# A change to a kernel

A Trainium2 kernel in Tile for eight cores. Each change is traced through the code before it is run; then its result is given, and at the end why.

## The inputs

From the reference program:

~~~python
D_MODEL = 1024
BATCH = 1
SEQ = 1024
DEPTH = 1
GDN_HEADS = 8
GDN_DK = 128
GDN_DV = 128
GDN_CONV = 4
GDN_CHUNK = 64
MLA_HEADS = 8
MLA_Q_RANK = 384
MLA_KV_RANK = 256
MLA_NOPE = 128
MLA_ROPE = 64
MLA_V = 128
ROPE_THETA = 10000.0
Q_BLOCK = 128
D_FF = 2816
FFN_CONV = 3
EPS = 1e-6
SPLIT_SIZES = (
    3 * GDN_HEADS * GDN_DK if GDN_DK == GDN_DV else 2 * GDN_HEADS * GDN_DK + GDN_HEADS * GDN_DV,
    GDN_HEADS * GDN_DV,
    GDN_HEADS,
    GDN_HEADS,
    MLA_Q_RANK,
    MLA_KV_RANK,
    MLA_ROPE,
    D_MODEL,
    D_MODEL,
)
D_IN = sum(SPLIT_SIZES)
kernel_name = "hybrid_gdn_mla_convffn_block"
_drawn_inputs = setup_float32
def setup_float32(seed: int = 0) -> dict:
    key = jax.random.key(0)
    ks = jax.random.split(key, 24)
    L, D = DEPTH, D_MODEL
    nrm = lambda k, shape, fan: jax.random.normal(k, shape, jnp.float32) * (fan ** -0.5)
    gain = lambda k, n: 1.0 + 0.05 * jax.random.normal(k, (L, n), jnp.float32)
    a_log = jnp.log(jax.random.uniform(ks[3], (L, GDN_HEADS), jnp.float32, 1.0, 16.0))
    dt = jnp.exp(jax.random.uniform(ks[4], (L, GDN_HEADS), jnp.float32, math.log(1e-3), math.log(1e-1)))
    dt_bias = dt + jnp.log(-jnp.expm1(-dt))
    return {
        "x": jax.random.normal(ks[0], (BATCH, SEQ, D), jnp.float32),
        "norm_mix_g": gain(ks[1], D),
        "w_in": nrm(ks[2], (L, D, D_IN), D),
        "conv_qkv_w": nrm(ks[5], (L, GDN_CONV, SPLIT_SIZES[0]), GDN_CONV),
        "gdn_a_log": a_log,
        "gdn_dt_bias": dt_bias,
        "gdn_norm_g": gain(ks[6], GDN_DV),
        "mla_q_norm_g": gain(ks[7], MLA_Q_RANK),
        "w_uq": nrm(ks[8], (L, MLA_Q_RANK, MLA_HEADS * (MLA_NOPE + MLA_ROPE)), MLA_Q_RANK),
        "mla_kv_norm_g": gain(ks[9], MLA_KV_RANK),
        "w_ukv": nrm(ks[10], (L, MLA_KV_RANK, MLA_HEADS * (MLA_NOPE + MLA_V)), MLA_KV_RANK),
        "w_o_gdn": nrm(ks[11], (L, GDN_HEADS * GDN_DV, D), GDN_HEADS * GDN_DV),
        "w_o_mla": nrm(ks[12], (L, MLA_HEADS * MLA_V, D), MLA_HEADS * MLA_V),
        "w_out": nrm(ks[13], (L, D, D), D),
        "norm_ffn_g": gain(ks[14], D),
        "w_up": nrm(ks[15], (L, D, 2 * D_FF), D),
        "conv_ffn_w": nrm(ks[16], (L, FFN_CONV, 2 * D_FF), FFN_CONV),
        "w_down": nrm(ks[17], (L, D_FF, D), D_FF),
        "norm_final_g": 1.0 + 0.05 * jax.random.normal(ks[18], (D,), jnp.float32),
    }
def setup_float32(seed=0):
    import zlib
    import numpy as np
    out = dict(_drawn_inputs(seed))
    spreads = {}
    factors = {'gdn_norm_g': 14.728, 'mla_q_norm_g': 8.0, 'mla_kv_norm_g': 8.0, 'norm_ffn_g': 5.809}
    for name, (base, spread) in spreads.items():
        noise = np.random.default_rng([zlib.crc32(name.encode()), seed]).standard_normal(out[name].shape)
        drawn = base * np.exp(spread * noise) if base else spread * noise
        out[name] = __import__('jax').numpy.asarray(drawn.astype(out[name].dtype))
    for name, factor in factors.items():
        out[name] = (out[name] * factor).astype(out[name].dtype)
    return out
def setup_inputs():
    return {k: jnp.asarray(v).astype(jnp.bfloat16) for k, v in setup_float32(0).items()}
~~~

## The kernel

This version passes the check below. Parts that the changes do not touch are left out, as marked.

~~~python
from contextlib import ExitStack
import numpy as np
import ml_dtypes
from concourse import mybir
import concourse.bass as bass
BF = mybir.dt.bfloat16
F = mybir.dt.float32
H = mybir.dt.float16
A = mybir.AluOpType
ACT = mybir.ActivationFunctionType
AX = mybir.AxisListType
GROUPS = [list(range(8))]
ALL = ("core_a", "core_b", "hbm")
NEG = -1.0e30
def input_shard_spec():
    return {
        "w_uq": (None, None, ALL),
        "w_ukv": (None, None, ALL),
        "gdn_a_log": (None, ALL),
        "gdn_dt_bias": (None, ALL),
    }
def _tables():
    p = np.arange(128)
    J, I = p[:, None], p[None, :]
    ident = (J == I).astype(np.float32)
# ... lines 26 to 36 left out
    cb = np.concatenate([ident, mask_u, mask_q] + levels + [rope], 1).astype(ml_dtypes.bfloat16)
# ... lines 38 to 40 left out
    tri = (J <= I).astype(np.float32)
    return cb, rows, tri
def kernel(tc, ins, outs):
    nc = tc.nc
    pid = nc.partition_id()
    cb_np, rows_np, tri_np = _tables()
    cb_d = nc.inline_tensor(cb_np, name="cb_tab")
    rows_d = nc.inline_tensor(rows_np, name="rows_tab")
    tri_d = nc.inline_tensor(tri_np, name="tri_tab")
    x = ins["x"][0]
    w_in = ins["w_in"][0]
    SC = float((128 + 64) ** -0.5)
    with tc.sbuf_pool(name="cst", bufs=1) as C, tc.sbuf_pool(name="ring", bufs=6) as WR, \
# ... lines 54 to 57 left out
        E = phase0.enter_context(tc.sbuf_pool(name="early", bufs=1))
        phase = ExitStack()
        PX = phase.enter_context(tc.sbuf_pool(name="phx", bufs=1))
        phase1 = ExitStack()
        P1 = phase1.enter_context(tc.sbuf_pool(name="pha", bufs=1))
        def xs(name, dt=BF):
            return PX.tile([128, 1024], dt, name=name, tag="xs", bufs=9)
        def psa(dt=F):
            return PA.tile([128, 1024], dt, name="psa", tag="psa")
        def psb(dt=F):
            n = 512 if dt == F else 1024
            return PB.tile([128, n], dt, name="psb", tag="psb")
        def bc(ap, n):
            return ap.unsqueeze(2).to_broadcast([ap.shape[0], ap.shape[1], n])
        def bm(ap, n):
            return ap.unsqueeze(1).to_broadcast([ap.shape[0], n, ap.shape[1]])
        def v3(ap, n=128):
            return ap.rearrange("p (a b) -> p a b", b=n)
        def nosync(inst, other):
            tc.add_manual_dep(inst.ins, other.ins.name, mybir.DependencyInfo(
                mybir.DependencyClass.NoSync, mybir.DependencyReason.DATA), reason="issue order")
        def sync_on(inst, other):
            tc.add_manual_dep(inst.ins, other.ins.name, mybir.DependencyInfo(
                mybir.DependencyClass.Sync, mybir.DependencyReason.DATA), reason="after")
        nc.scalar.preload_act_table_set("natural_log_exp_and_others")
        cb = C.tile([128, cb_np.shape[1]], BF, name="cb")
        NR = 8 + 8 + 3 + 2 + 1 + 12
        rowp = C.tile([NR, 128], BF, name="rowp")
        rowf = C.tile([44, 3, 128], BF, name="rowf")
        hd = C.tile([128, 2], BF, name="hd")
        xo = W.tile([128, 1024], BF, name="xo")
        xh = W.tile([2, 1024], BF, name="xh")
        xt = [xs("x%d" % t) for t in range(8)]
        rtab = C.tile([128, 66], F, name="rtab")
        tri = C.tile([128, 128], F, name="tri")
        nc.sync.dma_start(out=xo[:], in_=x[bass.ds(pid * 128, 128), :])
        nc.sync.dma_start(out=xh[:], in_=x[bass.ds(((pid + 7) % 8) * 128 + 126, 2), :])
        nc.scalar.dma_start(out=cb[:, 0:128], in_=cb_d[:, 0:128])
        for a0, a1, nm, eng in ((0, 8, "norm_mix_g", nc.scalar), (8, 16, "norm_ffn_g", nc.gpsimd), (16, 19, "mla_q_norm_g", nc.gpsimd),
                                (19, 21, "mla_kv_norm_g", nc.gpsimd), (21, 22, "gdn_norm_g", nc.gpsimd)):
            eng.dma_start(out=rowp[a0:a1, :], in_=ins[nm][0].rearrange("(k p) -> k p", p=128))
        for c in range(3):
            nc.scalar.dma_start(out=rowp[22 + 4 * c:26 + 4 * c, :],
                                in_=ins["conv_qkv_w"][0][:, bass.ds(pid * 128 + c * 1024, 128)])
        for t in range(8):
            nc.sync.dma_start(out=xt[t][:], in_=x[t * 128:(t + 1) * 128, :])
        wct = PX.tile([128, 8, 768], BF, name="wct", tag="wcs", bufs=1)
        wc = wct[:, :, 0:720]
        wc_dma = nc.sync.dma_start(out=wc, in_=w_in[:, 4096:4816].rearrange("(k p) c -> p k c", p=128))
        nc.sync.dma_start(out=hd[:, 0:1], in_=ins["gdn_a_log"][:, :].to_broadcast([128, 1]))
        nc.sync.dma_start(out=hd[:, 1:2], in_=ins["gdn_dt_bias"][:, :].to_broadcast([128, 1]))
        nc.sync.dma_start(out=tri[:], in_=tri_d[:, :])
        nc.sync.dma_start(out=rtab[:], in_=rows_d[bass.ds(pid * 128, 128), :])
        wq = P1.tile([128, 4, 8, 128], BF, name="wq")
        for c in (1, 0, 2, 3):
            nc.sync.dma_start(out=wq[:, c], in_=w_in[:, bass.ds(pid * 128 + c * 1024, 128)].rearrange("(k p) c -> p k c", p=128))
        nc.sync.dma_start(out=cb[:, 128:], in_=cb_d[:, 128:])
        wuq = W.tile([128, 3, 192], BF, name="wuq")
        nc.sync.dma_start(out=wuq[:], in_=ins["w_uq"][0].rearrange("(k p) c -> p k c", p=128))
        wukv = W.tile([128, 2, 256], BF, name="wukv")
        nc.sync.dma_start(out=wukv[:], in_=ins["w_ukv"][0].rearrange("(k p) c -> p k c", p=128))
        nc.sync.dma_start(out=rowf[:], in_=ins["conv_ffn_w"][0].rearrange("j (t p) -> t j p", p=128))
        ringdma = {}
        def ring(name):
            return WR.tile([128, 4, 1024], BF, name=name, tag="ring")
        def ring2(name, src):
            hs = []
            for i in range(2):
                t_ = ring(name + str(i))
                ringdma[name + str(i)] = nc.sync.dma_start(out=t_[:], in_=src[i * 512:(i + 1) * 512, :].rearrange("(k p) c -> p k c", p=128))
                hs.append(t_)
            return lambda k, c0, c1: hs[k // 4][:, k % 4, c0:c1]
        w_br = [None, None]
        w_br[0] = ring2("wbr0", w_in[:, 4816:4816 + 1024])
        w_oa = ring2("w_o_gdn", ins["w_o_gdn"][0])
        w_ob = ring2("w_o_mla", ins["w_o_mla"][0])
        w_ou = ring2("w_out", ins["w_out"][0])
        ident = cb[:, 0:128]
        identh = C.tile([128, 128], H, name="identh")
        nc.vector.tensor_copy(identh[:], ident)
        mask_u = cb[:, 128:256]
        mask_q = cb[:, 256:384]
        lev = [cb[:, 384 + l * 128:512 + l * 128] for l in range(7)]
        rope = cb[:, 384 + 896:384 + 896 + 1024]
        onesb = C.tile([128, 128], BF, name="onesb")
        nc.gpsimd.memset(onesb[:], 1.0)
        onesn = C.tile([128, 128], BF, name="onesn")
        nc.gpsimd.memset(onesn[:], 1.0 / 128)
        onesf = C.tile([128, 128], F, name="onesf")
        nc.gpsimd.memset(onesf[:], 1.0)
        cst = C.tile([128, 4], F, name="cst")
# ... lines 149 to 152 left out
        def newton(out, in_, scale, eps):
            sh = list(in_.shape)
            v = SM.tile(sh, F, name="nv", tag="nv%d" % sh[-1])
            y = SM.tile(sh, F, name="ny", tag="ny%d" % sh[-1])
            t = SM.tile(sh, F, name="nt", tag="nt%d" % sh[-1])
            nc.vector.tensor_scalar(v[:], in_, scale, eps, A.mult, A.add)
            nc.vector.tensor_scalar(y[:].bitcast(mybir.dt.int32), v[:].bitcast(mybir.dt.int32), -0.5, 1597463007.0, A.mult, A.add)
            for i in range(2):
                nc.vector.scalar_tensor_tensor(t[:], y[:], -0.5, y[:], A.mult, A.mult)
                nc.vector.tensor_tensor(t[:], t[:], v[:], A.mult)
                nc.vector.scalar_tensor_tensor(out if i == 1 else y[:], t[:], 1.5, y[:], A.add, A.mult)
        pcol_ps = psb(BF)
        nc.tensor.transpose(pcol_ps[:, 0:NR], rowp[:], ident[0:NR, 0:NR])
        pcol = C.tile([128, NR], F, name="pcol")
        nc.vector.tensor_copy(pcol[:], pcol_ps[:, 0:NR])
        g_mix, g_ffn, g_q, g_kv = pcol[:, 0:8], pcol[:, 8:16], pcol[:, 16:19], pcol[:, 19:21]
        g_gdn = pcol[:, 21:22]
        ssx = C.tile([128, 4], F, name="ssx")
        nc.gpsimd.memset(ssx[:], 1.0)
        rx2 = C.tile([128, 2], F, name="rx2")
        rx1 = C.tile([128, 1], F, name="rx1")
        rx = C.tile([128, 8, 1], F, name="rx")
        junk = xs("junk")
        nc.scalar.activation(junk[:, 0:512], xo[:, 0:512], ACT.Square, accum_out=ssx[:, 0:1])
        nc.vector.scalar_tensor_tensor(junk[:, 512:1024], xo[:, 512:1024], 1.0, xo[:, 512:1024], A.mult, A.mult, accum_out=ssx[:, 1:2])
        nc.vector.tensor_tensor(ssx[:, 0:1], ssx[:, 0:1], ssx[:, 1:2], A.add)
        newton(rx1[:], ssx[:, 0:1], 1.0 / 1024, 1e-6)
        with tc.collective(replica_groups=GROUPS, shared_outs=[rx[:]], sems=1) as cc:
            inc = cc.remote_dma_broadcast_einops(rx[:], rx1[:], remote_sem=cc.sems[0], repeat="R p f -> S p R f")
            cc.wait_inc(cc.sems[0], inc, acquire=[rx[:]])
        junk = xs("junk")
        nc.scalar.activation(junk[0:2, :], xh[:], ACT.Square, accum_out=ssx[0:2, 2:3])
        newton(rx2[0:2, 0:1], ssx[0:2, 2:3], 1.0 / 1024, 1e-6)
        dgx = P1.tile([128, 9, 128], H, name="dgx")
        dgh = P1.tile([2, 2], H, name="dgh")
        nc.vector.tensor_scalar(dgx[:, 8], ident, rx1[:, 0:1], None, A.mult)
        nc.vector.tensor_scalar(dgh[:], ident[0:2, 0:2], rx2[0:2, 0:1], None, A.mult)
        hT = P1.tile([128, 8, 1026], H, name="hT")
        nc.gpsimd.memset(hT[:, :, 0:2], 0.0)
        hTo = W.tile([128, 8, 130], H, name="hTo")
        for m0 in (0, 3, 6):
            nm_ = min(3, 8 - m0)
            ps = psb()
            for m in range(nm_):
                k = m0 + m
                nc.tensor.matmul(ps[:, m * 130:m * 130 + 2], xh[:, k * 128:(k + 1) * 128], dgh[:], start=True, stop=True)
                nc.tensor.matmul(ps[:, m * 130 + 2:(m + 1) * 130], xo[:, k * 128:(k + 1) * 128], dgx[:, 8], start=True, stop=True)
            nc.vector.tensor_tensor(hTo[:, m0:m0 + nm_], v3(ps[:, 0:nm_ * 130], 130), bc(g_mix[:, m0:m0 + nm_], 130), A.mult)
        diag = P1.tile([128, 12, 128], BF, name="diag")
        for c in range(3):
            for j in range(4):
                nc.gpsimd.tensor_scalar(diag[:, 4 * c + j], ident, pcol[:, 22 + 4 * c + j:23 + 4 * c + j], None, A.mult)
        for t in range(8):
            dgi = nc.vector.tensor_scalar(dgx[:, t], ident, rx[:, t], None, A.mult)
            if t == 0:
                sync_on(wc_dma, dgi)
        for g in range(2):
            for k in range(8):
                ps = psb()
                for q in range(4):
                    nc.tensor.matmul(ps[:, q * 128:(q + 1) * 128], xt[4 * g + q][:, k * 128:(k + 1) * 128], dgx[:, 4 * g + q], start=True, stop=True)
                dst = hT[:, k, 2 + g * 512:2 + (g + 1) * 512]
                if k % 2 == 0:
                    nc.scalar.activation(dst, ps[:, 0:512], ACT.Copy, scale=g_mix[:, k:k + 1])
                else:
                    nc.vector.tensor_scalar(dst, ps[:, 0:512], g_mix[:, k:k + 1], None, A.mult)
        pab = psb()
        for n in range(8):
            for k in range(8):
                nc.tensor.matmul(pab[:, n * 16:(n + 1) * 16], hT[:, k, 2 + n * 128:130 + n * 128], wc[:, k, 0:16], start=k == 0, stop=k == 7)
        ab = C.tile([128, 8, 16], F, name="ab")
        nc.vector.tensor_copy(ab[:], v3(pab[:, 0:128], 16))
        abh = C.tile([128, 2, 8], F, name="abh")
        nc.vector.tensor_copy(abh[:, 0].unsqueeze(2), ab[:, :, bass.ds(pid, 1)])
        nc.vector.tensor_copy(abh[:, 1].unsqueeze(2), ab[:, :, bass.ds(pid + 8, 1)])
        pq = psb()
        pkv = psb()
        for k in range(8):
            nc.tensor.matmul(pq[:, 0:384], hTo[:, k, 2:130], wc[:, k, 16:400], start=k == 0, stop=k == 7)
        for k in range(8):
            nc.tensor.matmul(pkv[:, 0:320], hTo[:, k, 2:130], wc[:, k, 400:720], start=k == 0, stop=k == 7)
        ssc = C.tile([128, 2], F, name="ssc")
        rc = C.tile([128, 2], F, name="rc")
        jc = xs("junk")
        nc.scalar.activation(jc[:, 0:384], pq[:, 0:384], ACT.Square, scale=float(384.0 ** -0.5), accum_out=ssc[:, 0:1])
        nc.scalar.activation(jc[:, 384:640], pkv[:, 0:256], ACT.Square, scale=1.0 / 16, accum_out=ssc[:, 1:2])
        newton(rc[:], ssc[:], 1.0, 1e-6)
# ... lines 240 to 242 left out
        kp = C.tile([128, 4, 32], F, name="kp")
# ... lines 244 to 255 left out
        cmy = W.tile([128, 768], H, name="cmy")
        nc.vector.tensor_tensor(v3(cmy[:, 0:640]), v3(pt[:, 0:640]), bc(pcol[:, 16:21], 128), A.mult)
        nc.vector.tensor_copy(cmy[:, 640:768], pt[:, 640:768])
        cT = W.tile([128, 8, 768], H, name="cT")
# ... lines 260 to 262 left out
        probe = C.tile([128, 1], H, name="probe")
# ... lines 264 to 267 left out
        hdf = C.tile([128, 2], F, name="hdf")
        nosync(nc.vector.tensor_copy(hdf[:], hd[:]), dgi)
        ea = C.tile([128, 1], F, name="ea")
        ea_i = nc.scalar.activation(ea[:], hdf[:, 0:1], ACT.Exp)
        xa = C.tile([128, 4, 8], F, name="xa")
# ... lines 273 to 275 left out
        nc.scalar.activation(xa[:, 2], xa[:, 1], ACT.Exp, scale=-1.0)
        lnops.append(nc.scalar.activation(xa[:, 2], xa[:, 2], ACT.Ln, bias=1.0))
        nc.vector.tensor_scalar(xa[:, 3], xa[:, 0], 0.0, None, A.max)
        nc.vector.tensor_tensor(xa[:, 3], xa[:, 3], xa[:, 2], A.add)
        glog = C.tile([128, 8], F, name="glog")
        nc.vector.tensor_scalar(glog[:], xa[:, 3], ea[:], -1.0, A.mult, A.mult)
        trig = E.tile([128, 8, 128], F, name="trig")
        nc.vector.tensor_tensor(trig[:], bm(tri[:], 8), bc(glog[:], 128), A.mult)
        pgc = psb()
        nc.tensor.matmul(pgc[:, 0:8], tri[:], glog[:], start=True, stop=True)
        gcol = C.tile([128, 8], F, name="gcol")
        nc.vector.tensor_copy(gcol[:], pgc[:, 0:8])
        ngc = C.tile([128, 8], F, name="ngc")
        nc.vector.tensor_scalar(ngc[:], gcol[:], -1.0, None, A.mult)
        pG = psa()
        for g in range(2):
            nc.tensor.matmul(pG[:, g * 512:(g + 1) * 512], onesf[:], trig[:].rearrange("p a b -> p (a b)")[:, g * 512:(g + 1) * 512], start=True, stop=True)
        egr = E.tile([128, 1024], BF, name="egr")
# ... lines 294 to 296 left out
        gl = C.tile([128, 8], F, name="gl")
        nc.vector.tensor_copy(gl[:].unsqueeze(2), v3(pG[:])[:, :, 127:128])
        dT = E.tile([128, 1024], BF, name="dT")
        for n in range(8):
            nc.scalar.activation(dT[:, n * 128:(n + 1) * 128], pG[:, n * 128:(n + 1) * 128], ACT.Exp, bias=ngc[:, n:n + 1])
        egl = C.tile([128, 8], F, name="egl")
        nc.scalar.activation(egl[:], gl[:], ACT.Exp)
        ecol = C.tile([128, 8], F, name="ecol")
        nc.scalar.activation(ecol[:], gcol[:], ACT.Exp)
        dcol = C.tile([128, 8], F, name="dcol")
        nc.vector.tensor_tensor(dcol[:], gl[:], gcol[:], A.subtract)
        nc.scalar.activation(dcol[:], dcol[:], ACT.Exp)
        act3 = {}
        beta = C.tile([128, 8], F, name="beta")
        def project(c, nm):
            zp = P1.tile([128, 1028], BF, name="zp" + nm, tag="zp", bufs=2)
            nc.gpsimd.memset(zp[:, 0:3], 0.0)
            pss2 = None if nm == "k" else psa()
            for g in range(2):
                ps = psb()[:] if nm == "k" else pss2[:, g * 512:(g + 1) * 512]
                for k in range(8):
                    nc.tensor.matmul(ps, wq[:, c, k], hT[:, k, 2 + g * 512:2 + (g + 1) * 512], start=k == 0, stop=k == 7)
                if g == 0:
                    nc.scalar.activation(zp[:, 3 + g * 512:3 + (g + 1) * 512], ps, ACT.Copy)
                else:
                    nc.vector.tensor_copy(zp[:, 3 + g * 512:3 + (g + 1) * 512], ps)
            pc = psa()
            for g in range(2):
                for j in range(4):
                    nc.tensor.matmul(pc[:, g * 512:(g + 1) * 512], diag[:, 4 * c + j], zp[:, g * 512 + j:g * 512 + j + 512], start=j == 0, stop=j == 3)
            th = P1.tile([128, 1024], BF, name="th", tag="th", bufs=2)
            ti = nc.scalar.activation(th[:], pc[:], ACT.Tanh, scale=0.5)
            for l_ in lnops:
                nosync(ti, l_)
            s2 = W.tile([128, 1040], BF, name="act_" + nm, tag="wa", bufs=4)[:, 0:1024]
            nc.vector.scalar_tensor_tensor(s2[:], th[:], 1.0, pc[:], A.add, A.mult)
            act3[nm] = s2
            if nm == "k":
                ti = nc.scalar.activation(beta[:], abh[:, 1], ACT.Tanh, scale=0.5)
                for l_ in lnops:
                    nosync(ti, l_)
                nc.vector.tensor_scalar(beta[:], beta[:], 0.5, 0.5, A.mult, A.add)
# ... lines 339 to 348 left out
        rk = C.tile([128, 8], F, name="rk")
# ... lines 350 to 352 left out
        rkb = C.tile([128, 3, 8], F, name="rkb")
# ... lines 354 to 368 left out
        U = xs("U")
        for g in range(2):
# ... lines 371 to 374 left out
            nc.vector.tensor_tensor(U[:, gs], ps[:], drk[:, gs], A.mult)
        def Uo_(l):
            uo = xs("Uo")
            (nc.vector if l < 2 else nc.gpsimd).tensor_tensor(v3(uo[:]), v3(U[:]), bm(lev[l], 8), A.mult)
            return uo
        Uo = [Uo_(0), Uo_(1)]
        T = [None, None]
        TT = [None, None]
        for g in range(2):
# ... lines 384 to 386 left out
            T[g] = PX.tile([128, 512], BF, name="T", tag="T", bufs=4)
            nc.vector.tensor_tensor(v3(T[g][:]), bm(ident, 4), v3(ps[:]), A.subtract)
            TT[g] = PX.tile([128, 512], BF, name="TT", tag="TT", bufs=4)
            nc.vector.tensor_tensor(v3(TT[g][:]), bm(ident, 4), v3(Uo[0][:, g * 512:(g + 1) * 512]), A.subtract)
        for l in range(1, 7):
            if l < 6:
                Uo.append(Uo_(l + 1))
            for g in range(2):
# ... lines 395 to 399 left out
                X = PX.tile([128, 512], BF, name="X", tag="X", bufs=3)
                nc.scalar.activation(X[:], ps[:], ACT.Copy, scale=-1.0)
                if l < 6:
# ... lines 403 to 407 left out
                    Tn = PX.tile([128, 512], BF, name="T", tag="T", bufs=4)
# ... lines 409 to 414 left out
                TTn = PX.tile([128, 512], BF, name="TT", tag="TT", bufs=4)
# ... lines 416 to 420 left out
        gg = W.tile([128, 1040], H, name="gg", tag="wa", bufs=4)[:, 0:1024]
        hg = C.tile([128, 1], F, name="hg")
        nc.vector.tensor_scalar(hg[:], g_gdn, 0.5, None, A.mult)
        ps = psa()
# ... lines 425 to 427 left out
        for g in range(2):
            gs = slice(g * 512, (g + 1) * 512)
            th = P1.tile([128, 512], H, name="thg", tag="thg", bufs=1)
# ... lines 431 to 434 left out
        phase1.close()
        S2 = phase1.enter_context(tc.sbuf_pool(name="phb", bufs=1, reuse_waits="tile"))
        rht = PX.tile([128, 8, 768], BF, name="rht", tag="wcs", bufs=1)
        vbk, kda, dq = rht[:, :, 0:256], rht[:, :, 256:512], rht[:, :, 512:768]
# ... lines 439 to 446 left out
        hb = C.tile([128, 8], F, name="hb")
# ... lines 448 to 460 left out
        qs = C.tile([128, 8], F, name="qs")
        nc.vector.tensor_copy(qs[:], pqs[:, 0:8])
        uw = S2.tile([128, 8, 256], BF, name="uw")
        PMT = S2.tile([128, 8, 256], BF, name="PMT")
# ... lines 465 to 484 left out
        S = [None]
        for n in range(7):
            ps = psb()
            nc.tensor.matmul(ps[:, 0:128], kda[:, n, 0:128], uw[:, n, 0:128], start=True, stop=n == 0)
            if n > 0:
                nc.tensor.matmul(ps[:, 0:128], PMT[:, n, 0:128], S[n][:], start=False, stop=True)
            sn = S2.tile([128, 128], BF, name="S", tag="S", bufs=8)
            nc.vector.tensor_copy(sn[:], ps[:, 0:128])
            S.append(sn)
        so_a = W.tile([128, 8, 130], H, name="so_a")
        so_b = W.tile([128, 8, 130], H, name="so_b")
        for so in (so_a, so_b):
            nc.gpsimd.memset(so[:, 0, 0:2], 0.0)
        for g in range(2):
            po = psb()
            for n in range(4 * g, 4 * g + 4):
                sl = slice((n % 4) * 128, (n % 4 + 1) * 128)
                if n > 0:
                    nc.tensor.matmul(po[:, sl], PMT[:, n, 128:256], S[n][:], start=True, stop=False)
                nc.tensor.matmul(po[:, sl], kda[:, n, 128:256], uw[:, n, 0:128], start=n == 0, stop=True)
            og = S2.tile([128, 512], BF, name="og", tag="og", bufs=2)
            nc.vector.tensor_tensor(og[:], po[:], gg[:, g * 512:(g + 1) * 512], A.mult)
            osq = S2.tile([128, 512], BF, name="osq", tag="osq", bufs=1)
            so_s = SM.tile([128, 4], F, name="so_s")
            for n in range(4):
                nc.scalar.activation(osq[:, n * 128:(n + 1) * 128], po[:, n * 128:(n + 1) * 128], ACT.Square, accum_out=so_s[:, n:n + 1])
            nc.vector.tensor_tensor(so_s[:], so_s[:], qs[:, 4 * g:4 * g + 4], A.add)
            ro = SM.tile([128, 4], F, name="ro")
            newton(ro[:], so_s[:], 1.0 / 128, 5.12e-10)
            pot = psb(H)
            on_ = S2.tile([128, 512], H, name="on_", tag="on_", bufs=1)
            for n in range(4):
                nc.vector.tensor_scalar(on_[:, n * 128:(n + 1) * 128], og[:, n * 128:(n + 1) * 128], ro[:, n:n + 1], None, A.mult)
                nc.tensor.transpose(pot[:, n * 128:(n + 1) * 128], on_[:, n * 128:(n + 1) * 128], identh)
            nc.vector.tensor_scalar(so_a[:, 4 * g:4 * g + 4, 2:130], v3(pot[:, 0:512]), hg[:], None, A.mult)
        nc.vector.tensor_copy(so_a[:, 1:8, 0:2], so_a[:, 0:7, 128:130])
        cfw = C.tile([128, 3, 44], F, name="cfw")
        for j in range(3):
            pf = psb(BF)
            nc.tensor.transpose(pf[:, 0:44], rowf[:, j], ident[0:44, 0:44])
            nc.vector.tensor_copy(cfw[:, j, 0:22], pf[:, 0:22])
            nc.vector.tensor_scalar(cfw[:, j, 22:44], pf[:, 22:44], 0.5, None, A.mult)
        sig = {}
        def branch(b):
            sg = W.tile([128, 8, 130], H, name="sig%d" % b)
            for m0 in (0, 6):
                ps = psa()
                nm_ = min(6, 8 - m0)
                for m in range(nm_):
                    o_ = (m // 3) * 512 + (m % 3) * 130
                    for k in range(8):
                        nc.tensor.matmul(ps[:, o_:o_ + 130], w_br[b](k, (m0 + m) * 128, (m0 + m + 1) * 128), hTo[:, k], start=k == 0, stop=k == 7)
                for b_ in range((nm_ + 2) // 3):
                    w_ = min(3, nm_ - 3 * b_)
                    ti = nc.scalar.activation(sg[:, m0 + 3 * b_:m0 + 3 * b_ + w_], v3(ps[:, b_ * 512:b_ * 512 + w_ * 130], 130), ACT.Tanh, scale=0.5)
                    for l_ in lnops:
                        nosync(ti, l_)
            nc.gpsimd.tensor_scalar(sg[:], sg[:], 0.5, 0.5, A.mult, A.add)
            sig[b] = sg
        branch(0)
        wsw = E.tile([128, 3, 128], BF, name="wsw")
# ... lines 546 to 548 left out
        qn = E.tile([128, 1024], H, name="qn")
        qp = E.tile([128, 1024], H, name="qp")
        kn = E.tile([128, 1024], H, name="kn")
        for nm, w_, r0, nj in (("kn", lambda j: wukv[:, j, 0:128], 3, 2), ("qn", lambda j: wuq[:, j, 0:128], 0, 3), ("qp", lambda j: wsw[:, j], 0, 3)):
# ... lines 553 to 560 left out
        vv = E.tile([128, 8, 128], BF, name="vv")
        ps = psa()
        for n in range(8):
            for j in range(2):
                nc.tensor.matmul(ps[:, n * 128:(n + 1) * 128], cT[:, n, (3 + j) * 128:(4 + j) * 128], wukv[:, j, 128:256], start=j == 0, stop=j == 1)
        nc.scalar.activation(vv[:], v3(ps[:]), ACT.Copy)
        wlate = []
        for k in range(8):
            t_ = xs("wlate%d" % k)
            nc.sync.dma_start(out=t_[:], in_=w_in[k * 128:(k + 1) * 128, 4816 + 1024:4816 + 2048])
            wlate.append(t_)
        w_br[1] = lambda k, c0, c1: wlate[k][:, c0:c1]
        mx = C.tile([128, 8, 4], F, name="mx")
        pob = None
        for i in range(8):
            nw = (i + 1) * 128
            ps = psa()
            isl = slice(i * 128, (i + 1) * 128)
            for c0 in range(0, nw, 512):
                c1 = min(nw, c0 + 512)
                last = c1 == nw
                nc.tensor.matmul(ps[:, c0:c1], qn[:, isl], kn[:, c0:c1], start=True, stop=False)
                nc.tensor.matmul(v3(ps[:, c0:c1]), qp[:, isl], cT[:, c0 // 128:c1 // 128, 640:768], start=False, stop=not last)
            nc.tensor.matmul(ps[:, isl], ident, mask_q, start=False, stop=True)
            nc.vector.tensor_reduce(mx[:, i, 0:1], ps[:, 0:nw], AX.X, A.max)
            nc.vector.tensor_scalar(mx[:, i, 1:2], mx[:, i, 0:1], -SC, None, A.mult)
            pi = S2.tile([128, 1024], BF, name="pi", tag="pi", bufs=2)
            nc.scalar.activation(pi[:, 0:nw], ps[:, 0:nw], ACT.Exp, scale=SC, bias=mx[:, i, 1:2], accum_out=mx[:, i, 2:3])
            nc.vector.reciprocal(mx[:, i, 3:4], mx[:, i, 2:3])
            dgr = S2.tile([128, 128], H, name="dgr", tag="dgr", bufs=2)
            nc.vector.tensor_scalar(dgr[:], ident, mx[:, i, 3:4], None, A.mult)
            pT = S2.tile([128, 1024], BF, name="pT", tag="pT", bufs=2)
            for c0 in range(0, nw, 512):
                c1 = min(nw, c0 + 512)
                pp = psb()
                for j in range(c0 // 128, c1 // 128):
                    nc.tensor.matmul(pp[:, j * 128 - c0:(j + 1) * 128 - c0], pi[:, j * 128:(j + 1) * 128], dgr[:], start=True, stop=True)
                if c0 == 0:
                    nc.scalar.activation(pT[:, c0:c1], pp[:, 0:c1 - c0], ACT.Copy)
                else:
                    nc.vector.tensor_copy(pT[:, c0:c1], pp[:, 0:c1 - c0])
            if i % 4 == 0:
                pob = psb()
            for j in range(i + 1):
                nc.tensor.matmul(pob[:, (i % 4) * 128:(i % 4 + 1) * 128], vv[:, j], pT[:, j * 128:(j + 1) * 128], start=j == 0, stop=j == i)
            if i % 4 == 3:
                nc.scalar.activation(so_b[:, i - 3:i + 1, 2:130], v3(pob[:]), ACT.Copy)
        nc.vector.tensor_copy(so_b[:, 1:8, 0:2], so_b[:, 0:7, 128:130])
        branch(1)
        rec = []
        waits = []
        for so, nm in ((so_a, "ao_a"), (so_b, "ao_b")):
            ao = W.tile([128, 8, 130], H, name=nm)
# ... lines 614 to 621 left out
        C2 = phase.enter_context(tc.sbuf_pool(name="phc2", bufs=1, reuse_waits="tile"))
        S2 = phase.enter_context(tc.sbuf_pool(name="phc3", bufs=1, reuse_waits="tile"))
        wd = []
        for gi in range(3):
            n = min(8, 22 - gi * 8)
            wd.append((C2 if gi < 2 else S2).tile([128, n, 1024], BF, name="wd%d" % gi))
        gfin = C2.tile([128, 1024], BF, name="gfin")
        mT = W.tile([128, 1040], H, name="mT", tag="wa", bufs=4)[:].rearrange("p (a b) -> p a b", b=130)
        yb = W.tile([128, 1040], H, name="yb", tag="wa", bufs=4)[:].rearrange("p (a b) -> p a b", b=130)
        first_ya = None
        for ph, (wt, ao) in enumerate(((w_oa, rec[0]), (w_ob, rec[1]))):
            for m0 in (0, 3, 6):
# ... lines 634 to 643 left out
                else:
                    tm = SM.tile([128, 3, 130], H, name="tm", bufs=2)
                    nc.vector.tensor_tensor(tm[:, 0:nm_], pv3, sig[1][:, m0:m0 + nm_], A.mult)
                    nc.vector.tensor_tensor(mT[:, m0:m0 + nm_], tm[:, 0:nm_], yb[:, m0:m0 + nm_], A.add)
        x2T = C1.tile([128, 8, 130], BF, name="x2T")
        x2g = C1.tile([128, 8, 130], BF, name="x2g")
        x2s = C1.tile([128, 8, 130], BF, name="x2s")
# ... lines 651 to 668 left out
        r2 = C.tile([128, 130], H, name="r2")
        newton(r2[:], pss[:, 0:130], 1.0 / 1024, 1e-6)
        nc.vector.tensor_tensor(r2[:, 0:2], r2[:, 0:2], rtab[:, 64:66], A.mult)
        h2 = C1.tile([128, 8, 130], H, name="h2")
        nc.vector.tensor_tensor(h2[:], x2g[:], bm(r2[:], 8), A.mult)
        gT = C1.tile([128, 22, 128], H, name="gT")
        pd = psa()
        wup = ins["w_up"][0]
        def load_wd(gi):
            n = min(8, 22 - gi * 8)
            return nc.sync.dma_start(out=wd[gi][:], in_=ins["w_down"][0][gi * 1024:gi * 1024 + n * 128, :].rearrange("(k p) c -> p k c", p=128))
        sync_on(load_wd(0), first_ya)
        for gi in range(11):
            if gi == 4:
                sync_on(load_wd(1), first_ya)
            if gi == 9:
                sync_on(load_wd(2), first_ya)
                nc.sync.dma_start(out=gfin[:], in_=ins["norm_final_g"][:].unsqueeze(0).to_broadcast([128, 1024]))
            f0 = gi * 2
            wu = ring("wu%d" % gi)
            wuv = wu[:].rearrange("p a b -> p (a b)")
            ws = [wuv[:, 2048 * s_:2048 * (s_ + 1)].rearrange("p (k c) -> p k c", k=8) for s_ in range(2)]
            for s_ in range(2):
                wdma = nc.sync.dma_start(out=ws[s_], in_=wup[:, 2816 * s_ + f0 * 128:2816 * s_ + (f0 + 2) * 128].rearrange("(k p) c -> p k c", p=128))
                if gi < 2:
                    sync_on(wdma, first_ya)
            ub = S2.tile([128, 2, 2, 130], H, name="ub", tag="ub", bufs=3)
            t0 = S2.tile([128, 2, 2, 128], H, name="t0", tag="t0", bufs=2)
            t1 = S2.tile([128, 2, 2, 128], H, name="t1", tag="t1", bufs=2)
            t2 = S2.tile([128, 2, 2, 128], H, name="t2", tag="t2", bufs=2)
# ... lines 699 to 712 left out
            th = S2.tile([128, 2, 128], H, name="fth", tag="fth", bufs=2)
            nc.scalar.activation(th[:], t0[:, 0], ACT.Tanh, scale=0.5)
            sl_ = S2.tile([128, 2, 128], H, name="fsl", tag="fsl", bufs=2)
            nc.vector.scalar_tensor_tensor(sl_[:], th[:], 1.0, t0[:, 0], A.add, A.mult)
            nc.vector.tensor_tensor(gT[:, f0:f0 + 2], sl_[:], t0[:, 1], A.mult)
        ssf = C.tile([128, 2], F, name="ssf")
        rf = C.tile([128, 1], F, name="rf")
        jf = C1.tile([128, 1024], BF, name="jf")
        fo0 = S2.tile([128, 512], BF, name="fo0")
        fo1 = S2.tile([128, 514], BF, name="fo1")
        all0 = S2.tile([128, 8, 512], BF, name="all0")
        all1 = S2.tile([128, 8, 514], BF, name="all1")
# ... lines 725 to 746 left out
        rall = C.tile([128, 8, 1], F, name="rall")
# ... lines 748 to 753 left out
~~~

## The check

Each version is built for the chip and then run in the instruction-level simulator with its race detector on. The run must end, and the outputs must be finite and agree with the reference within bounds. A version can fail by a data race, a semaphore race, a deadlock, NaN or inf, wrong values, a read of memory that it has not written, or a refusal by the build. The simulator fills memory that was never written with NaN and refuses most reads of bytes that still belong to an earlier tile. Tile gives a tile its slot at its first write; tiles of one tag take their slots in the order in which the code first writes them, while other ready work may be reordered; a deadlock over slots is found when the kernel is built.

## Change 1, to the kernel above

~~~diff
--- before.py
+++ after.py
@@ -99,24 +99,30 @@
         for c in range(3):
             nc.scalar.dma_start(out=rowp[22 + 4 * c:26 + 4 * c, :],
                                 in_=ins["conv_qkv_w"][0][:, bass.ds(pid * 128 + c * 1024, 128)])
+        late_dmas = []
+        late_dve = []
         for t in range(8):
-            nc.sync.dma_start(out=xt[t][:], in_=x[t * 128:(t + 1) * 128, :])
+            d_ = nc.sync.dma_start(out=xt[t][:], in_=x[t * 128:(t + 1) * 128, :])
+            if t >= 6:
+                late_dmas.append(d_)
         wct = PX.tile([128, 8, 768], BF, name="wct", tag="wcs", bufs=1)
         wc = wct[:, :, 0:720]
-        wc_dma = nc.sync.dma_start(out=wc, in_=w_in[:, 4096:4816].rearrange("(k p) c -> p k c", p=128))
-        nc.sync.dma_start(out=hd[:, 0:1], in_=ins["gdn_a_log"][:, :].to_broadcast([128, 1]))
-        nc.sync.dma_start(out=hd[:, 1:2], in_=ins["gdn_dt_bias"][:, :].to_broadcast([128, 1]))
-        nc.sync.dma_start(out=tri[:], in_=tri_d[:, :])
-        nc.sync.dma_start(out=rtab[:], in_=rows_d[bass.ds(pid * 128, 128), :])
+        def sdma(**kw):
+            late_dmas.append(nc.sync.dma_start(**kw))
+        sdma(out=wc, in_=w_in[:, 4096:4816].rearrange("(k p) c -> p k c", p=128))
+        sdma(out=hd[:, 0:1], in_=ins["gdn_a_log"][:, :].to_broadcast([128, 1]))
+        sdma(out=hd[:, 1:2], in_=ins["gdn_dt_bias"][:, :].to_broadcast([128, 1]))
+        sdma(out=tri[:], in_=tri_d[:, :])
+        sdma(out=rtab[:], in_=rows_d[bass.ds(pid * 128, 128), :])
         wq = P1.tile([128, 4, 8, 128], BF, name="wq")
         for c in (1, 0, 2, 3):
-            nc.sync.dma_start(out=wq[:, c], in_=w_in[:, bass.ds(pid * 128 + c * 1024, 128)].rearrange("(k p) c -> p k c", p=128))
-        nc.sync.dma_start(out=cb[:, 128:], in_=cb_d[:, 128:])
+            sdma(out=wq[:, c], in_=w_in[:, bass.ds(pid * 128 + c * 1024, 128)].rearrange("(k p) c -> p k c", p=128))
+        sdma(out=cb[:, 128:], in_=cb_d[:, 128:])
         wuq = W.tile([128, 3, 192], BF, name="wuq")
-        nc.sync.dma_start(out=wuq[:], in_=ins["w_uq"][0].rearrange("(k p) c -> p k c", p=128))
+        sdma(out=wuq[:], in_=ins["w_uq"][0].rearrange("(k p) c -> p k c", p=128))
         wukv = W.tile([128, 2, 256], BF, name="wukv")
-        nc.sync.dma_start(out=wukv[:], in_=ins["w_ukv"][0].rearrange("(k p) c -> p k c", p=128))
-        nc.sync.dma_start(out=rowf[:], in_=ins["conv_ffn_w"][0].rearrange("j (t p) -> t j p", p=128))
+        sdma(out=wukv[:], in_=ins["w_ukv"][0].rearrange("(k p) c -> p k c", p=128))
+        sdma(out=rowf[:], in_=ins["conv_ffn_w"][0].rearrange("j (t p) -> t j p", p=128))
         ringdma = {}
         def ring(name):
             return WR.tile([128, 4, 1024], BF, name=name, tag="ring")
@@ -134,7 +140,7 @@
         w_ou = ring2("w_out", ins["w_out"][0])
         ident = cb[:, 0:128]
         identh = C.tile([128, 128], H, name="identh")
-        nc.vector.tensor_copy(identh[:], ident)
+        late_dve.append(nc.vector.tensor_copy(identh[:], ident))
         mask_u = cb[:, 128:256]
         mask_q = cb[:, 256:384]
         lev = [cb[:, 384 + l * 128:512 + l * 128] for l in range(7)]
@@ -160,11 +166,12 @@
             for i in range(2):
                 nc.vector.scalar_tensor_tensor(t[:], y[:], -0.5, y[:], A.mult, A.mult)
                 nc.vector.tensor_tensor(t[:], t[:], v[:], A.mult)
-                nc.vector.scalar_tensor_tensor(out if i == 1 else y[:], t[:], 1.5, y[:], A.add, A.mult)
+                last = nc.vector.scalar_tensor_tensor(out if i == 1 else y[:], t[:], 1.5, y[:], A.add, A.mult)
+            return last
         pcol_ps = psb(BF)
         nc.tensor.transpose(pcol_ps[:, 0:NR], rowp[:], ident[0:NR, 0:NR])
         pcol = C.tile([128, NR], F, name="pcol")
-        nc.vector.tensor_copy(pcol[:], pcol_ps[:, 0:NR])
+        late_dve.append(nc.vector.tensor_copy(pcol[:], pcol_ps[:, 0:NR]))
         g_mix, g_ffn, g_q, g_kv = pcol[:, 0:8], pcol[:, 8:16], pcol[:, 16:19], pcol[:, 19:21]
         g_gdn = pcol[:, 21:22]
         ssx = C.tile([128, 4], F, name="ssx")
@@ -172,15 +179,18 @@
         rx2 = C.tile([128, 2], F, name="rx2")
         rx1 = C.tile([128, 1], F, name="rx1")
         rx = C.tile([128, 8, 1], F, name="rx")
-        junk = xs("junk")
+        junk = E.tile([128, 8, 128], F, name="junk0", tag="trig", bufs=1)[:].rearrange("p a b -> p (a b)")
         nc.scalar.activation(junk[:, 0:512], xo[:, 0:512], ACT.Square, accum_out=ssx[:, 0:1])
         nc.vector.scalar_tensor_tensor(junk[:, 512:1024], xo[:, 512:1024], 1.0, xo[:, 512:1024], A.mult, A.mult, accum_out=ssx[:, 1:2])
         nc.vector.tensor_tensor(ssx[:, 0:1], ssx[:, 0:1], ssx[:, 1:2], A.add)
-        newton(rx1[:], ssx[:, 0:1], 1.0 / 1024, 1e-6)
+        rx1_i = newton(rx1[:], ssx[:, 0:1], 1.0 / 1024, 1e-6)
+        for d_ in late_dmas:
+            sync_on(d_, rx1_i)
+        for d_ in late_dve:
+            nosync(d_, rx1_i)
         with tc.collective(replica_groups=GROUPS, shared_outs=[rx[:]], sems=1) as cc:
             inc = cc.remote_dma_broadcast_einops(rx[:], rx1[:], remote_sem=cc.sems[0], repeat="R p f -> S p R f")
             cc.wait_inc(cc.sems[0], inc, acquire=[rx[:]])
-        junk = xs("junk")
         nc.scalar.activation(junk[0:2, :], xh[:], ACT.Square, accum_out=ssx[0:2, 2:3])
         newton(rx2[0:2, 0:1], ssx[0:2, 2:3], 1.0 / 1024, 1e-6)
         dgx = P1.tile([128, 9, 128], H, name="dgx")
@@ -204,15 +214,13 @@
                 nc.gpsimd.tensor_scalar(diag[:, 4 * c + j], ident, pcol[:, 22 + 4 * c + j:23 + 4 * c + j], None, A.mult)
         for t in range(8):
             dgi = nc.vector.tensor_scalar(dgx[:, t], ident, rx[:, t], None, A.mult)
-            if t == 0:
-                sync_on(wc_dma, dgi)
         for g in range(2):
             for k in range(8):
                 ps = psb()
                 for q in range(4):
                     nc.tensor.matmul(ps[:, q * 128:(q + 1) * 128], xt[4 * g + q][:, k * 128:(k + 1) * 128], dgx[:, 4 * g + q], start=True, stop=True)
                 dst = hT[:, k, 2 + g * 512:2 + (g + 1) * 512]
-                if k % 2 == 0:
+                if k % 2 == 0 or k == 7:
                     nc.scalar.activation(dst, ps[:, 0:512], ACT.Copy, scale=g_mix[:, k:k + 1])
                 else:
                     nc.vector.tensor_scalar(dst, ps[:, 0:512], g_mix[:, k:k + 1], None, A.mult)
@@ -225,8 +233,8 @@
         abh = C.tile([128, 2, 8], F, name="abh")
         nc.vector.tensor_copy(abh[:, 0].unsqueeze(2), ab[:, :, bass.ds(pid, 1)])
         nc.vector.tensor_copy(abh[:, 1].unsqueeze(2), ab[:, :, bass.ds(pid + 8, 1)])
-        pq = psb()
-        pkv = psb()
+        pqk = psa()
+        pq, pkv = pqk[:, 0:384], pqk[:, 512:832]
         for k in range(8):
             nc.tensor.matmul(pq[:, 0:384], hTo[:, k, 2:130], wc[:, k, 16:400], start=k == 0, stop=k == 7)
         for k in range(8):
@@ -279,7 +287,7 @@
         nc.vector.tensor_tensor(xa[:, 3], xa[:, 3], xa[:, 2], A.add)
         glog = C.tile([128, 8], F, name="glog")
         nc.vector.tensor_scalar(glog[:], xa[:, 3], ea[:], -1.0, A.mult, A.mult)
-        trig = E.tile([128, 8, 128], F, name="trig")
+        trig = E.tile([128, 8, 128], F, name="trig", tag="trig", bufs=1)
         nc.vector.tensor_tensor(trig[:], bm(tri[:], 8), bc(glog[:], 128), A.mult)
         pgc = psb()
         nc.tensor.matmul(pgc[:, 0:8], tri[:], glog[:], start=True, stop=True)
@@ -309,7 +317,7 @@
         act3 = {}
         beta = C.tile([128, 8], F, name="beta")
         def project(c, nm):
-            zp = P1.tile([128, 1028], BF, name="zp" + nm, tag="zp", bufs=2)
+            zp = P1.tile([128, 1028], BF, name="zp" + nm, tag="zp", bufs=3)
             nc.gpsimd.memset(zp[:, 0:3], 0.0)
             pss2 = None if nm == "k" else psa()
             for g in range(2):
@@ -324,7 +332,7 @@
             for g in range(2):
                 for j in range(4):
                     nc.tensor.matmul(pc[:, g * 512:(g + 1) * 512], diag[:, 4 * c + j], zp[:, g * 512 + j:g * 512 + j + 512], start=j == 0, stop=j == 3)
-            th = P1.tile([128, 1024], BF, name="th", tag="th", bufs=2)
+            th = P1.tile([128, 1024], BF, name="th", tag="th", bufs=1)
             ti = nc.scalar.activation(th[:], pc[:], ACT.Tanh, scale=0.5)
             for l_ in lnops:
                 nosync(ti, l_)
@@ -495,29 +503,6 @@
         so_b = W.tile([128, 8, 130], H, name="so_b")
         for so in (so_a, so_b):
             nc.gpsimd.memset(so[:, 0, 0:2], 0.0)
-        for g in range(2):
-            po = psb()
-            for n in range(4 * g, 4 * g + 4):
-                sl = slice((n % 4) * 128, (n % 4 + 1) * 128)
-                if n > 0:
-                    nc.tensor.matmul(po[:, sl], PMT[:, n, 128:256], S[n][:], start=True, stop=False)
-                nc.tensor.matmul(po[:, sl], kda[:, n, 128:256], uw[:, n, 0:128], start=n == 0, stop=True)
-            og = S2.tile([128, 512], BF, name="og", tag="og", bufs=2)
-            nc.vector.tensor_tensor(og[:], po[:], gg[:, g * 512:(g + 1) * 512], A.mult)
-            osq = S2.tile([128, 512], BF, name="osq", tag="osq", bufs=1)
-            so_s = SM.tile([128, 4], F, name="so_s")
-            for n in range(4):
-                nc.scalar.activation(osq[:, n * 128:(n + 1) * 128], po[:, n * 128:(n + 1) * 128], ACT.Square, accum_out=so_s[:, n:n + 1])
-            nc.vector.tensor_tensor(so_s[:], so_s[:], qs[:, 4 * g:4 * g + 4], A.add)
-            ro = SM.tile([128, 4], F, name="ro")
-            newton(ro[:], so_s[:], 1.0 / 128, 5.12e-10)
-            pot = psb(H)
-            on_ = S2.tile([128, 512], H, name="on_", tag="on_", bufs=1)
-            for n in range(4):
-                nc.vector.tensor_scalar(on_[:, n * 128:(n + 1) * 128], og[:, n * 128:(n + 1) * 128], ro[:, n:n + 1], None, A.mult)
-                nc.tensor.transpose(pot[:, n * 128:(n + 1) * 128], on_[:, n * 128:(n + 1) * 128], identh)
-            nc.vector.tensor_scalar(so_a[:, 4 * g:4 * g + 4, 2:130], v3(pot[:, 0:512]), hg[:], None, A.mult)
-        nc.vector.tensor_copy(so_a[:, 1:8, 0:2], so_a[:, 0:7, 128:130])
         cfw = C.tile([128, 3, 44], F, name="cfw")
         for j in range(3):
             pf = psb(BF)
@@ -571,10 +556,9 @@
             wlate.append(t_)
         w_br[1] = lambda k, c0, c1: wlate[k][:, c0:c1]
         mx = C.tile([128, 8, 4], F, name="mx")
-        pob = None
-        for i in range(8):
+        for i in (3, 7, 2, 6, 1, 5, 0, 4):
             nw = (i + 1) * 128
-            ps = psa()
+            ps = psa() if i >= 4 else psb()
             isl = slice(i * 128, (i + 1) * 128)
             for c0 in range(0, nw, 512):
                 c1 = min(nw, c0 + 512)
@@ -584,12 +568,12 @@
             nc.tensor.matmul(ps[:, isl], ident, mask_q, start=False, stop=True)
             nc.vector.tensor_reduce(mx[:, i, 0:1], ps[:, 0:nw], AX.X, A.max)
             nc.vector.tensor_scalar(mx[:, i, 1:2], mx[:, i, 0:1], -SC, None, A.mult)
-            pi = S2.tile([128, 1024], BF, name="pi", tag="pi", bufs=2)
+            pi = S2.tile([128, 1024], BF, name="pi", tag="pi", bufs=3)
             nc.scalar.activation(pi[:, 0:nw], ps[:, 0:nw], ACT.Exp, scale=SC, bias=mx[:, i, 1:2], accum_out=mx[:, i, 2:3])
             nc.vector.reciprocal(mx[:, i, 3:4], mx[:, i, 2:3])
-            dgr = S2.tile([128, 128], H, name="dgr", tag="dgr", bufs=2)
+            dgr = S2.tile([128, 128], H, name="dgr", tag="dgr", bufs=3)
             nc.vector.tensor_scalar(dgr[:], ident, mx[:, i, 3:4], None, A.mult)
-            pT = S2.tile([128, 1024], BF, name="pT", tag="pT", bufs=2)
+            pT = S2.tile([128, 1024], BF, name="pT", tag="pT", bufs=3)
             for c0 in range(0, nw, 512):
                 c1 = min(nw, c0 + 512)
                 pp = psb()
@@ -599,13 +583,35 @@
                     nc.scalar.activation(pT[:, c0:c1], pp[:, 0:c1 - c0], ACT.Copy)
                 else:
                     nc.vector.tensor_copy(pT[:, c0:c1], pp[:, 0:c1 - c0])
-            if i % 4 == 0:
-                pob = psb()
+            pob = psb()
             for j in range(i + 1):
-                nc.tensor.matmul(pob[:, (i % 4) * 128:(i % 4 + 1) * 128], vv[:, j], pT[:, j * 128:(j + 1) * 128], start=j == 0, stop=j == i)
-            if i % 4 == 3:
-                nc.scalar.activation(so_b[:, i - 3:i + 1, 2:130], v3(pob[:]), ACT.Copy)
-        nc.vector.tensor_copy(so_b[:, 1:8, 0:2], so_b[:, 0:7, 128:130])
+                nc.tensor.matmul(pob[:, 0:128], vv[:, j], pT[:, j * 128:(j + 1) * 128], start=j == 0, stop=j == i)
+            nc.scalar.activation(so_b[:, i, 2:130], pob[:, 0:128], ACT.Copy)
+        sob_i = nc.vector.tensor_copy(so_b[:, 1:8, 0:2], so_b[:, 0:7, 128:130])
+        so_s = C.tile([128, 8], F, name="so_s")
+        og = S2.tile([128, 1024], BF, name="og")
+        osq = S2.tile([128, 512], BF, name="osq")
+        for g in range(2):
+            po = psb()
+            for n in range(4 * g, 4 * g + 4):
+                sl = slice((n % 4) * 128, (n % 4 + 1) * 128)
+                if n > 0:
+                    nc.tensor.matmul(po[:, sl], PMT[:, n, 128:256], S[n][:], start=True, stop=False)
+                nc.tensor.matmul(po[:, sl], kda[:, n, 128:256], uw[:, n, 0:128], start=n == 0, stop=True)
+            for n in range(4 * g, 4 * g + 4):
+                sl = slice((n % 4) * 128, (n % 4 + 1) * 128)
+                nc.scalar.activation(osq[:, sl], po[:, sl], ACT.Square, accum_out=so_s[:, n:n + 1])
+            nc.vector.tensor_tensor(og[:, g * 512:(g + 1) * 512], po[:], gg[:, g * 512:(g + 1) * 512], A.mult)
+        nc.vector.tensor_tensor(so_s[:], so_s[:], qs[:], A.add)
+        ro = C.tile([128, 8], F, name="ro")
+        newton(ro[:], so_s[:], 1.0 / 128, 5.12e-10)
+        on_ = S2.tile([128, 1024], H, name="on_")
+        pot = psb(H)
+        for n in range(8):
+            nc.vector.tensor_scalar(on_[:, n * 128:(n + 1) * 128], og[:, n * 128:(n + 1) * 128], ro[:, n:n + 1], None, A.mult)
+            nc.tensor.transpose(pot[:, n * 128:(n + 1) * 128], on_[:, n * 128:(n + 1) * 128], identh)
+        nc.vector.tensor_scalar(so_a[:, :, 2:130], v3(pot[:]), hg[:], None, A.mult)
+        nc.vector.tensor_copy(so_a[:, 1:8, 0:2], so_a[:, 0:7, 128:130])
         branch(1)
         rec = []
         waits = []
@@ -677,12 +683,12 @@
         def load_wd(gi):
             n = min(8, 22 - gi * 8)
             return nc.sync.dma_start(out=wd[gi][:], in_=ins["w_down"][0][gi * 1024:gi * 1024 + n * 128, :].rearrange("(k p) c -> p k c", p=128))
-        sync_on(load_wd(0), first_ya)
+        sync_on(load_wd(0), sob_i)
         for gi in range(11):
             if gi == 4:
-                sync_on(load_wd(1), first_ya)
+                sync_on(load_wd(1), sob_i)
             if gi == 9:
-                sync_on(load_wd(2), first_ya)
+                sync_on(load_wd(2), sob_i)
                 nc.sync.dma_start(out=gfin[:], in_=ins["norm_final_g"][:].unsqueeze(0).to_broadcast([128, 1024]))
             f0 = gi * 2
             wu = ring("wu%d" % gi)
@@ -691,7 +697,7 @@
             for s_ in range(2):
                 wdma = nc.sync.dma_start(out=ws[s_], in_=wup[:, 2816 * s_ + f0 * 128:2816 * s_ + (f0 + 2) * 128].rearrange("(k p) c -> p k c", p=128))
                 if gi < 2:
-                    sync_on(wdma, first_ya)
+                    sync_on(wdma, sob_i)
             ub = S2.tile([128, 2, 2, 130], H, name="ub", tag="ub", bufs=3)
             t0 = S2.tile([128, 2, 2, 128], H, name="t0", tag="t0", bufs=2)
             t1 = S2.tile([128, 2, 2, 128], H, name="t1", tag="t1", bufs=2)
~~~

### Trace

1. The hunks, in diff order.
 - `late_dmas` collects the `xt[6]` and `xt[7]` loads, and through `sdma` the loads of `wc`, `hd`, `tri`, `rtab`, `wq`, `cb[:, 128:]`, `wuq`, `wukv` and `rowf`.
 - `late_dve` collects the `identh` and `pcol` copies; `newton` returns `last`.
 - `junk` moves from tag `xs` to E tag `trig`, fp32; the second `xs("junk")` goes. Late DMAs get a Sync edge on `rx1_i`, late copies a NoSync edge.
 - The `wc_dma` edge on `dgi` goes; k == 7 is evacuated by ScalarE.
 - `pq` and `pkv` become two slices of one psa tile.
 - `trig` gets an explicit tag; zp goes from 2 to 3 bufs, th from 2 to 1.
 - The GDN output block moves behind attention, with wider `og`, `on_`, `so_s` and `ro`.
 - Attention runs in order 3, 7, 2, 6, 1, 5, 0, 4; scores for i < 4 use psb; `pi`, `dgr` and `pT` have 3 bufs; `pob` is per i.
 - `load_wd` and the first `wu` loads wait on `sob_i` instead of `first_ya`.

2. Do the new early edges close a cycle? `rx1_i` ends the chain xo load, two squares into `junk`, the add in `ssx`, `newton`. The xo load is not in `late_dmas` and is the first DMA written. `ssx` gets its memset on gpsimd. None of these reads `cb`, `pcol`, `identh`, `xt` or `hd`. So late DMA → `rx1_i` → xo has no way back.

3. Slots on that chain: if `junk` were still an xs tile, its first write would come after those of x6 and x7, which now wait for `rx1_i`, and that would be a cycle. The new line `E.tile([128, 8, 128], F, name="junk0", tag="trig", bufs=1)` takes it out of xs. E's tag `trig` has one slot of 8 × 128 × 4 = 4096 bytes; `junk0` is its first tile. Its last access is the Square of `xh` into `junk[0:2, :]`, which needs only `xh`. `trig` is written much later, from `tri` and `glog`, so its slot does come free. The halves 0:512 and 512:1024 are disjoint between ScalarE and VectorE, and the `xh` Square is on ScalarE over rows tracked by Tile.

4. The pcol copy waits behind `rx1_i`, so `pcol_ps` holds one psb slot longer. Does anything before `rx1_i` take psb? The squares and `newton` use no PSUM. The next psb tile is for `hTo`, after. Both NoSync edges join VectorE instructions to a VectorE instruction, where the queue order is what the edge asks for; data are still covered by Tile's own tracking. `pcol`'s readers (`g_mix`, `diag`) depend on the copy as before.

5. xs order afterwards: x0 to x7 fill 8 of 9 slots, and `jc` takes the ninth. Then `U`, `Uo` and others take slots as x tiles finish their matmuls. Two earlier xs tiles fewer only relaxes this. `wc` without the `dgi` edge still has its RAW edges to the pab, pq and pkv matmuls. Uses of the name `wc_dma` in the unprinted lines cannot be checked; the printed uses are gone.

6. psa for pq and pkv: a psa row is 1024 × 4 = 4096 bytes, two banks. `pqk[:, 0:384]` lies in the first and `pqk[:, 512:832]` in the second, so the two accumulation groups do not share a zero region (the Trainium skill, PSUM, gives one bank as what a first matmul clears). Slices such as `pkv[:, 0:320]` fit width 320. Readers `pq[:, 0:384]` and `pkv[:, 0:256]` fit too. The readers in lines 240 to 255 are left out.

7. project: with th at one buffer, the next Tanh waits until `scalar_tensor_tensor(s2...)` has read the previous th. That instruction needs only th and `pc`, so no cycle. The pool grows by one zp of 2056 bytes (plus padding) and shrinks by one th of 2048.

8. Moved GDN block: who writes what it reads? `S[1]` to `S[7]` are seven tiles in eight slots, none evicted. `PMT`, `uw` and `kda` (inside `rht`, tag `wcs`, one buffer) have no printed later tile of their tag. `gg` is the fourth `wa` tile after the three act tiles; mT and yb come later in the code and take slots of finished tiles. `qs`, `hg` and `identh` live in C. All written, all still held.

9. Its arithmetic by hand. g = 0, n = 0: no PMT matmul, `start=n == 0` gives start and stop together. n = 1: PMT start, kda stop, next columns; each group closes before the next starts in that bank. g = 1, n = 7: `S[7]` exists, sl is 384:512, `so_s[:, 7:8]`. All eight columns of `so_s` are written before `qs` is added. `pot = psb(H)` has 1024 × 2 = 2048 bytes, one bank, and eight transposes fill it; fp16 input gives fp16 output. `v3(pot[:])` is 8 × 128, matching `so_a[:, :, 2:130]`. Columns 0:2 of block 0 come from the memset, the others from the copy. osq is overwritten at g = 1 by the same engine and never read. ScalarE and VectorE both read `po`; Tile's bank tracking serializes them.

10. Attention, i = 3 first: nw = 512, ps is a psb of 512 fp32, exactly one bank. One chunk, last is True, stop is deferred to the mask matmul. i = 7: ps is psa, chunks 0:512 and 512:1024 in separate banks, mask in the second. i = 2: nw = 384, all in one bank. i = 0: nw = 128. i = 4 last: the second chunk is 512:640, and pp columns 0:128. `pT` is written in 0:nw and read up to (i+1) × 128 = nw; `pi` likewise. `so_b[:, i, 2:130]` is written for all eight i before `sob_i`.

11. Could psb starve? Per i the first writes are ps (i < 4), pp once or twice, pob. ps is freed by the max and Exp, which precede pp's inputs; pp by its copy, pob by its own copy. Each frees from its own reader without needing a later psb tile, so a small buffer count would only slow it.

12. Space: phb gains a 2048-byte `pi`, 2048 of `pT`, 256 of `dgr` and 1024 of `on_`. Printed phb tiles: 4096 + 4096 + 2048 + 2048 + 1024 + 2048 + 6144 + 768 + 6144 = 28416 bytes. It takes the place of P1, whose printed tiles include wq 8192, hT 16416, diag 3072, dgx 2304, zp about 6200, th 2048 and thg 1024, about 39 KiB. Unless hidden tiles add much, P1 stays the larger.

13. `load_wd` on `sob_i`: this lets wd be fetched while the GDN block may still read phb tiles such as `PMT`. Do the bytes overlap? The pools are entered with `reuse_waits="tile"`, and wd's write waits for the old tiles' accesses. The dropped edge was an added delay on top of that. wd is on the SP queue after the wlate loads that branch(1) needs, and waits only on local readers. wu0 still waits for its ring slot. No cycle appears.

14. Weighing: the riskiest new access is the early wd write over phb and PX memory, closed by the per-tile reuse waits; next is `junk` against the delayed x6 and x7, closed by the E slot. No printed line yields a fault, so the forecast is that the version passes, with the unseen lines as residual risk.

Verdict before the run: it passes the check (chance of passing: 82 in 100).

### Result

The version passed the check.

## Why change 1 passed

A near version deadlocked:

~~~text
concourse.bass_interp.DeadlockException: Deadlock detected!
Core 0, ins I-162, InstDMACopy from kernel.py::105 deadlocked waiting for instruction I-232, InstTensorScalarPtr from kernel.py::169 to complete in instruction I-162
Core 0, ins I-163, InstDMACopy from kernel.py::105 deadlocked waiting for instruction I-232, InstTensorScalarPtr from kernel.py::169 to complete in instruction I-163
Core 0, ins I-163, InstDMACopy from kernel.py::105 deadlocked waiting for instruction I-162, InstDMACopy from kernel.py::105 to start in instruction I-163
[cut]
~~~

From that version to this one:

~~~diff
--- before.py
+++ after.py
@@ -180,5 +180,5 @@
         rx1 = C.tile([128, 1], F, name="rx1")
         rx = C.tile([128, 8, 1], F, name="rx")
-        junk = xs("junk")
+        junk = E.tile([128, 8, 128], F, name="junk0", tag="trig", bufs=1)[:].rearrange("p a b -> p (a b)")
         nc.scalar.activation(junk[:, 0:512], xo[:, 0:512], ACT.Square, accum_out=ssx[:, 0:1])
         nc.vector.scalar_tensor_tensor(junk[:, 512:1024], xo[:, 512:1024], 1.0, xo[:, 512:1024], A.mult, A.mult, accum_out=ssx[:, 1:2])
@@ -192,5 +192,4 @@
             inc = cc.remote_dma_broadcast_einops(rx[:], rx1[:], remote_sem=cc.sems[0], repeat="R p f -> S p R f")
             cc.wait_inc(cc.sems[0], inc, acquire=[rx[:]])
-        junk = xs("junk")
         nc.scalar.activation(junk[0:2, :], xh[:], ACT.Square, accum_out=ssx[0:2, 2:3])
         newton(rx2[0:2, 0:1], ssx[0:2, 2:3], 1.0 / 1024, 1e-6)
@@ -289,5 +288,5 @@
         glog = C.tile([128, 8], F, name="glog")
         nc.vector.tensor_scalar(glog[:], xa[:, 3], ea[:], -1.0, A.mult, A.mult)
-        trig = E.tile([128, 8, 128], F, name="trig")
+        trig = E.tile([128, 8, 128], F, name="trig", tag="trig", bufs=1)
         nc.vector.tensor_tensor(trig[:], bm(tri[:], 8), bc(glog[:], 128), A.mult)
         pgc = psb()
~~~

The risk is the new edge `sync_on(d_, rx1_i)`, with `late_dmas` holding the loads of `xt[6]` and `xt[7]`. `rx1_i` closes the chain of the two squares into `junk`, the add in `ssx` and `newton`. In the near version `junk = xs("junk")` shares the tag of x0 to x7.

The rule that decides is stated under The check: tiles of one tag are first written in code order. So `junk` could not be written before x6 and x7, which wait for `rx1_i`, which waits for `junk`. A free ninth slot (`bufs=9`) does not help, because order, not space, binds.

The message fits. I-162 and I-163 at `d_ = nc.sync.dma_start(out=xt[t][:]...` are the two late x loads, and both wait for I-232, the last instruction of `newton`. I-163 also waits for I-162 to start. The leg from I-232 back through the squares is in the cut part; the two versions differ in the pool, tag and dtype of `junk`, in the second `xs("junk")`, which goes, and in the explicit tag of `trig`, and that difference removes this leg alone.

The passing version has the same two edges. It is protected by `junk = E.tile([128, 8, 128], F, name="junk0", tag="trig", bufs=1)`: `junk0` is the first tile of `trig`, and `trig` itself is written much later, after `junk0` was last used.

On a chip. No chip run of this version is shown, and a pass in the simulator leaves that open.

The trace in hindsight. The forecast was right. Step 3 decided it, naming the cycle that the near run's printed waits and the repair bear out.

Step 3, "needs only `xh`": the Square also writes `junk[0:2, :]` after both squares and `ssx` after its memset; none of these waits on a late load.

Step 7, "needs only th and `pc`": its output `s2` also needs a `wa` slot, of four.

Step 12, "about 39 KiB": the listed P1 tiles sum to 39224 bytes, about 38.3 KiB; the comparison stands.

Step 14 ranked the early `wd` write above `junk`; the near run broke at `junk`.

Steps 6, 8, 12 and 13 rested partly on left-out lines: readers of `pq`, writes of `PMT` and `uw`, hidden tiles, and the exchange before `wd`. The pass settles these for the simulator.

To carry over. When loads gain a Sync edge on a computed value, check whether any tile on the way to that value shares a pool tag with those loads and is first written after them; a free slot does not lift the order of first writes.
